# A change to a kernel

A Trainium2 kernel in raw Bass. Each change is traced through the code before it is run; then its result is given, and at the end why.

## The inputs

From the reference program:

~~~python
D_MODEL = 2048
BATCH = 1
SEQ = 256
DEPTH = 2
DEC_BATCH = 8
DEC_SEQ = 8
PAST_LEN = 2048
PAGE_SIZE = 128
N_A = DEPTH // 2
N_B = DEPTH - N_A
CONV_CH = D_MODEL
CONV_W = 3
N_HEADS = 16
N_KV = 4
GRP = N_HEADS // N_KV
HEAD_DIM = D_MODEL // N_HEADS
N_BRANCH = 3
BLK = 64
N_SEL = 16
WINDOW = 512
Q_BLK = 64
ROPE_THETA = 10000.0
EPS = 1e-6
NEG = -1e30
FORCE = 1e3
kernel_name = 'yoco_shortconv_nsa_step'
_drawn_inputs = setup_inputs
def setup_inputs(seed: int = 0) -> dict:
    key = jax.random.key(seed)
    ks = jax.random.split(key, 18)
    n_pages = PAST_LEN // PAGE_SIZE
    n_used = DEC_BATCH * n_pages
    n_pool = n_used + max(1, n_used // 4)
    win_buf = min(WINDOW, PAST_LEN)
    HD = N_HEADS * HEAD_DIM
    def nrm(k, shape, scale=1.0):
        return jax.random.normal(k, shape, jnp.float32) * scale
    return {
        'x_prompt': nrm(ks[0], (BATCH, SEQ, D_MODEL)),
        'x_sample': nrm(ks[1], (DEC_BATCH, DEC_SEQ, D_MODEL)),
        'state_conv': nrm(ks[2], (N_A, DEC_BATCH, CONV_W - 1, CONV_CH)),
        'cache_kv': nrm(ks[3], (n_pool, PAGE_SIZE, 4, N_KV, HEAD_DIM)),
        'state_win': nrm(ks[4], (DEC_BATCH, win_buf, 2, N_KV, HEAD_DIM)),
        'page_table': jax.random.permutation(ks[5], n_pool)[:n_used].reshape(DEC_BATCH, n_pages).astype(jnp.int32),
        'g_a': 1.0 + nrm(ks[6], (N_A, D_MODEL), 0.02),
        'w_in_a': nrm(ks[7], (N_A, D_MODEL, 4 * CONV_CH), D_MODEL ** -0.5),
        'conv_w': nrm(ks[8], (N_A, CONV_W, CONV_CH), CONV_W ** -0.5),
        'w_out_a': nrm(ks[9], (N_A, CONV_CH, D_MODEL), CONV_CH ** -0.5),
        'g_kv': 1.0 + nrm(ks[10], (D_MODEL,), 0.02),
        'w_kv': nrm(ks[11], (D_MODEL, N_BRANCH * 2 * N_KV * HEAD_DIM), D_MODEL ** -0.5),
        'g_k': 1.0 + nrm(ks[12], (N_BRANCH, HEAD_DIM), 0.02),
        'w_cmp': (1.0 + nrm(ks[13], (BLK, 2, N_KV), 0.1)) / BLK,
        'g_b': 1.0 + nrm(ks[14], (N_B, D_MODEL), 0.02),
        'w_qz': nrm(ks[15], (N_B, D_MODEL, 4 * HD + N_BRANCH * N_HEADS), D_MODEL ** -0.5),
        'g_q': 1.0 + nrm(ks[16], (N_B, HEAD_DIM), 0.02),
        'w_out_b': nrm(ks[17], (N_B, HD, D_MODEL), HD ** -0.5),
    }
def setup_inputs(seed=0):
    import zlib
    import numpy as np
    out = dict(_drawn_inputs(seed))
    spreads = {}
    factors = {'cache_kv': 3.613, 'g_kv': 2.858, 'g_k': 4.137, 'w_cmp': 8.0, 'g_b': 8.0, 'g_q': 8.0}
    for name, (base, spread) in spreads.items():
        noise = np.random.default_rng([zlib.crc32(name.encode()), seed]).standard_normal(out[name].shape)
        drawn = base * np.exp(spread * noise) if base else spread * noise
        out[name] = __import__('jax').numpy.asarray(drawn.astype(out[name].dtype))
    for name, factor in factors.items():
        out[name] = (out[name] * factor).astype(out[name].dtype)
    return out
~~~

## The kernel

This version passes the check below. Parts that the changes do not touch are left out, as marked.

~~~python
from contextlib import ExitStack
import numpy as np
import concourse.bass as bass
import concourse.mybir as mybir
F32 = mybir.dt.float32
FR = mybir.dt.float32r
BF16 = mybir.dt.bfloat16
I32 = mybir.dt.int32
ACT = mybir.ActivationFunctionType
ALU = mybir.AluOpType
AX = mybir.AxisListType
P = 128
D = 2048
KT = D // P
NP = 256
B, T = 8, 8
NS = B * T
NT = NP + NS
H, G = 16, 4
R = H // G
HD = 128
PAST, PAGE, BLK, WIN = 2048, 128, 64, 512
N_SEL = 16
NPG = PAST // PAGE
NBK = PAST // BLK
PBK = NP // BLK
MID = NBK - 2
KEEP = N_SEL - 3
EPS = 1e-6
NEG = -1e30
SCALE = HD ** -0.5
UNIT = 256
GATES = 3 * H
WS = 4
WSZ = KT // 4 * UNIT
GK = 2
GSZ = GK * UNIT
GPS = WSZ // GSZ
HS = 4
HALF = KT // 2 // GK
ZS = 2
CS = 2
CPG = 4
TPP = CPG * PAGE // P
GPSQ = NPG // CPG
VS = 5
VSZ = 2 * G * HD
TOK = ((0, P), (P, P), (NP, NS))
class Chain:
    def __init__(self, eng, sem):
        self.eng, self.sem, self.base, self.n = eng, sem, 0, 0
    def __call__(self, ins):
        self.n += 1
        ins.then_inc(self.sem, 1)
        self.eng.wait_ge(self.sem, self.base + self.n)
    def enter(self, i, per):
        self.start, self.per = self.base + self.n, per
        self.base, self.n = i * per + self.start, 0
    def leave(self, trips):
        assert self.n == self.per, (self.n, self.per)
        self.base, self.n = self.start + trips * self.per, 0
T_USES = ([("keys", c, g) for c in range(2) for g in range(G)] + [("probs_win", 0, 0)]
# ... lines 63 to 65 left out
NTU = len(T_USES)
assert NTU % 2 == 0
CHUNKS = 1 + PAST // 512
NSU = CHUNKS + 4
NMU = 12
KEY_USE = (0, 2, 4, 8, 10)
VWIN_USE, VSEL_USE, V_USES = 6, 12, 20
def build(nc, ins, consts, outs, scratch):
# ... lines 74 to 77 left out
    with ExitStack() as ctx:
        def sem(name):
            return ctx.enter_context(nc.semaphore(name))
        ps = ctx.enter_context(nc.psum_tensor("ps", [P, 8, 512], F32))
        def sb(name, *shape, dt=F32):
            return ctx.enter_context(nc.sbuf_tensor(name, [P, *shape], dt))
# ... lines 84 to 96 left out
        WRING = 7168
# ... lines 98 to 101 left out
        BIG = 30720
        big = sb("big", BIG)
        class Region:
            def __init__(self, lo, hi):
                self.at, self.hi = lo, hi
            def take(self, *shape):
                n = int(np.prod(shape))
                v = big[:, self.at:self.at + n]
                self.at += n
                assert self.at <= self.hi, ("region", self.at, self.hi)
                if len(shape) > 1:
                    names = "abcd"[:len(shape)]
                    v = v.rearrange(f"p ({' '.join(names)}) -> p {' '.join(names)}", **dict(zip(names, shape)))
                return v
# ... lines 116 to 119 left out
        VLO = WSZ + 2048
        assert ZS * GSZ <= WSZ and VLO + (VS - 1) * VSZ <= WRING and VLO + VSZ >= WS * WSZ
        vslot = [wring[:, VLO + s * VSZ:VLO + (s + 1) * VSZ].rearrange("p (k c) -> p k c", k=2) for s in range(VS - 1)]
        XLO = BIG - KT * NT
# ... lines 124 to 135 left out
        HEADS = tmp.at
# ... lines 137 to 161 left out
        zS = main.take(3, H, NS)
        oS = main.take(3, B, H * T)
        LATE = main.at
        KTb = main.take(G, 512)
        Pp = KTb.rearrange("p g k -> p (g k)")[:, 0:4 * 384].rearrange("p (a q) -> p a q", a=4)
        S = main.take(WIN + NS + PAST + NS)
        PT = [main.take(4, P) for _ in range(2)]
# ... lines 169 to 174 left out
        vst = main.take(2, 2, HD)
# ... lines 176 to 189 left out
        oTs = late.take(H, NS)
        oadd = late.take(H, NS)
        xst = [late.take(2, NT) for _ in range(2)]
        ysb = [late.take(3, UNIT) for _ in range(2)]
        WN, SL, SN = WIN, WIN + NS, WIN + NS + PAST
        CS_BANKS = (5, 6, 7, 3)
        KT_BANKS, VT_BANKS = (2, 3, 1), (6, 7, 0)
# ... lines 197 to 204 left out
        hi_out, split_out, hn_raw, hn_hid = sem("hi_out"), sem("split_out"), sem("hn_raw"), sem("hn_hid")
# ... lines 206 to 208 left out
        c_out, h_used, e_out, zc_used, b_used, y_out = (sem(n) for n in (
            "c_out", "h_used", "e_out", "zc_used", "b_used", "y_out"))
# ... lines 211 to 213 left out
        dchain, achain = sem("dchain"), sem("achain")
# ... lines 215 to 223 left out
        s_full, s_free, m_full, m_free = sem("s_full"), sem("s_free"), sem("m_full"), sem("m_free")
# ... lines 225 to 229 left out
        ots_out, xst_out, y_full, y_free = sem("ots_out"), sem("xst_out"), sem("y_full"), sem("y_free")
        y_stored = [sem("y_stored0"), sem("y_stored1")]
        U_MIX, U_KV, U_QUERY, U_OUT = 64, 80, 104, 120
        G_Z = U_OUT * HALF
        ZG = 3 * KT // GK
        G_OUT = G_Z + B * ZG
        HDALL = H * HD
        def wload(sp, w, half, col, use, n):
            col = sp.snap(col)
            for q in range(2):
                s, row = (2 * n + q) % WS, (2 * half + q) * D // 4
                sp.wait_ge(split_out, use * HALF + GPS * (q + 1))
                sp.sem_inc(w_asked, 1)
                sp.dma_start(slot[s], w[row:row + D // 4, bass.ds(col, UNIT)]
                             .rearrange("(k p) c -> p k c", p=P)).then_inc(w_full[s], 16)
# ... lines 245 to 262 left out
        NORM_A, MIXED, NORM_KV, NORM_B, GATED = range(1, 6)
        RAWS = (NORM_A, NORM_KV, NORM_B)
        PIECES = KT // GK
        piece = lambda q: slice(GK * q, GK * q + GK)
        def normed(buf):
            return lambda q: [((slice(None), piece(q)), buf[q % len(buf)])]
        def mixed(q):
            return [((slice(None), piece(q)), yT[:, piece(q)])]
        def gated(q):
            return [((slice(None), piece(q), slice(0, NP)), qP[:, piece(q)]),
                    ((slice(None), piece(q), slice(NP, NT)), oTs[:, piece(q)])]
        SMAX, SSUM = 52, 56
        N_CONSTS = 13 + P // (BLK // TPP)
        block = ctx.enter_context(nc.Block())
        @block.sync
        def _(sp):
            sp.dma_start(ident[:], consts["ident"]).then_inc(x_in[0], 16)
            for half in range(2):
                cols = slice(half * D // 2, (half + 1) * D // 2)
                for tt, (t0, n) in enumerate(TOK[:2]):
                    sp.dma_start(xin[:, tt, cols], x_prompt[0, t0:t0 + n, cols]).then_inc(x_in[half], 16)
                sp.dma_start(xin[0:NS, 2, cols], x_sample.rearrange("b t d -> (b t) d")[:, cols]).then_inc(x_in[half], 16)
            sp.dma_start(ones[:], consts["ones"]).then_inc(x_in[1], 16)
            sp.dma_start(vecs[0:16, :], g_a.rearrange("l (k p) -> (l k) p", p=P)).then_inc(misc_in, 16)
# ... lines 287 to 294 left out
            for t, name in ((group, "group"), (causal, "causal"), (cosT, "cosT"), (sinT, "sinT"),
                            (newmask, "newmask"), (winmask, "winmask"), (trif, "tri"), (pcmask, "pcmask"), (pckeep, "pckeep"),
                            (inblk, "inblk")):
                sp.dma_start(t[:] if t is not trif else t, consts[name]).then_inc(consts_in, 16)
            sp.dma_start(ptab[0:1, :], page_table.rearrange("(o b) n -> o (b n)", o=1)).then_inc(consts_in, 16)
            for lo in (0, BLK):
# ... lines 301 to 325 left out
            def window_copy(b):
                sp.dma_start(win_s[bass.ds(b, 1), 0:WIN - T].rearrange("o l c g d -> o (l c g d)"),
                             state_win[bass.ds(b, 1), T:WIN].rearrange("o l c g d -> o (l c g d)")).then_inc(wcopy, 16)
# ... lines 329 to 338 left out
            def zload(i, use):
                u, kk, s = use // 8, use % 8, use % ZS
                col = sp.snap(i * UNIT + (1 + u) * HDALL)
                sp.wait_ge(split_out, i * ZG + (G_Z + WS * GPS - ZS + use + 1))
                sp.dma_start(zslot[s], w_qz[0, kk * GK * P:(kk + 1) * GK * P, bass.ds(col, UNIT)]
                             .rearrange("(k p) c -> p k c", p=P)).then_inc(z_full[s], 16)
            def vload(i, use, first, window, chunk, part, which):
# ... lines 346 to 350 left out
                if first and s == VS - 1:
                    sp.wait_ge(x1_store, 16)
                    sp.wait_ge(hn_out, PIECES * NORM_B)
                srcs = []
                for k in range(2):
# ... lines 356 to 365 left out
            def gload(i, u):
                row = sp.snap(i * 2 + u * H)
                if u or not isinstance(i, int):
                    sp.wait_ge(gb_used, i * 3 + u)
                sp.dma_start(gbc, gates_dram[bass.ds(row, 2), :].rearrange("(o h) t -> o h t", o=1)
                             .to_broadcast([P, 2, NT])).then_inc(gb_full, 16)
# ... lines 372 to 387 left out
                    if n < 4:
                        zload(i, 20 + n)
                    if n == 4:
                        gload(i, 2)
                    vload(i, VSEL_USE + n, False, False, n // 2, n % 2, 1)
            main_step(0, True)
            with sp.Fori(1, B) as i:
                main_step(i, False)
            def out_load(i, n, first):
                if first and n == 0:
                    sp.wait_ge(m_full, B * NMU + 1)
                if first and n == 1:
                    sp.wait_ge(ots_out, 1)
                    sp.dma_start(xT, x1_dram.rearrange("p (k t) -> p k t", k=KT)).then_inc(x1_back, 16)
                for q in range(2):
                    s, row, col = (2 * n + q) % WS, (2 * (n % 2) + q) * D // 4, i * 4 * UNIT + n // 2 * UNIT
                    sp.wait_ge(split_out, G_OUT + (i * 8 + n) * HALF + GPS * (q + 1))
                    sp.dma_start(slot[s], w_out_b[0, row:row + D // 4, col:col + UNIT]
                                 .rearrange("(k p) c -> p k c", p=P)).then_inc(w_full[s], 16)
            for i in range(2):
                for n in range(8):
                    out_load(i, n, i == 0)
            sp.wait_ge(wcopy, 16 * B)
            sp.wait_ge(cs_store, 32)
            sp.wait_ge(x1_store, 16)
# ... lines 413 to 416 left out
        def _(pool):
# ... lines 418 to 432 left out
            def rest_of(g, raw, h):
                pool.wait_ge(hi_out, g + 1)
                nc.gpsimd.tensor_tensor(w_lo[:, h], raw, as_f32(w_hi[:, h]), ALU.subtract).then_inc(split_out, 1)
            def split(g, raw, h):
                pool.wait_ge(w_used, g + 1)
                pool.sem_inc(w_asked, 1)
                nc.gpsimd.tensor_scalar(w_hi[:, h], raw, 1.0, 0.0, ALU.mult, ALU.add).then_inc(hi_out, 1)
                rest_of(g, raw, h)
            def rests(lo, hi):
                with pool.Fori(lo * HALF // (WS * GPS), hi * HALF // (WS * GPS)) as j:
                    for g in range(WS * GPS):
                        rest_of(j * (WS * GPS) + g, slot[g // GPS][:, g % GPS * GK:(g % GPS + 1) * GK, :], g % HS)
# ... lines 445 to 448 left out
            def zsplit(i, n):
                pool.wait_ge(z_full[n % ZS], i * (16 * ZG // ZS) + 16 * (n // ZS + 1))
                split(i * ZG + (G_Z + n), zslot[n % ZS], n % HS)
            def stage_sample(i):
                nc.gpsimd.tensor_copy(vcst, vcT[:, bass.ds(i, 1)].rearrange("p o g n -> p (o g) n")).then_inc(st_sample, 1)
                nc.gpsimd.tensor_copy(kcst, kcT[:, bass.ds(i, 1)].rearrange("p o g n -> p (o g) n")).then_inc(st_sample, 1)
                nc.gpsimd.tensor_copy(qSb, qS[:, bass.ds(i, 1), :].rearrange("p o c -> p (o c)")).then_inc(st_sample, 1)
            def step(i, more):
                pool.wait_ge(m_full, i * NMU + 1)
                nc.gpsimd.tensor_copy(qst, qP[:, bass.ds(i * 2, 2), :]).then_inc(st_prompt, 1)
                for br in range(2):
                    nc.gpsimd.tensor_copy(vst[:, br], vts[:, br, 0:2, bass.ds(i // 2 * HD, HD)]).then_inc(st_prompt, 1)
                nc.gpsimd.tensor_copy(pvst[0:PBK, :], pcV[0:PBK, bass.ds(i // 2, 1), :].rearrange("p o d -> p (o d)")).then_inc(st_prompt, 1)
                for n in range(HS, 20):
# ... lines 463 to 465 left out
                if more:
                    pool.wait_ge(s_full, i * NSU + CHUNKS)
                    stage_sample(i + 1)
                    for n in range(ZG, ZG + HS):
# ... lines 470 to 493 left out
        def _(pe):
            def mm(out, lhsT, rhs, start=True, stop=True, **kw):
                return nc.tensor.matmul(out, lhsT, rhs, start=start, stop=stop, **kw)
            def tr(out, in_):
                n = in_.shape[0]
                return nc.tensor.transpose(out, in_, ident[0:n, 0:n])
# ... lines 500 to 509 left out
            pe.wait_ge(tpa_free, 8)
            tr(ps[:, 0, 0:100], vecs[0:100, :]).then_inc(vec_full, 1)
            for kt in range(KT):
                last = tr(ps[:, 1, kt * 2 * B:(kt + 1) * 2 * B], stin[0:2 * B, kt * P:(kt + 1) * P])
            last.then_inc(vec_full, 1)
            def sum_partitions(n, bank):
                for q in range(4):
                    pe.wait_ge(sum_out, 4 * (n - 1) + q + 1)
                    last = mm(ps[:, bank, 0:NT], ones[:], ssum[:, q, :], start=q == 0, stop=q == 3)
                last.then_inc(sum_full, 1)
            sum_partitions(1, 4)
            def products(out, w, x, start, stop):
                (wh, wl), (xh, xl) = w, x
                mm(out, wh, xh, start=start, stop=False, skip_group_check=True)
                mm(out, wh, xl, start=False, stop=False, skip_group_check=True)
                return mm(out, wl, xh, start=False, stop=stop, skip_group_check=True)
            def granule(g, k, c):
                return w_hi[:, g % HS, k, c], w_lo[:, g % HS, k, c]
            def split_wait(g):
                pe.wait_ge(split_out, g + (WS * GPS + 1))
            def half_unit(g0, bank, half, filled=0, aside=None):
                for g in range(HALF):
                    split_wait(g0 + g)
# ... lines 533 to 582 left out
            def head_sums(q):
                pe.wait_ge(sqr_out, 2 + q + 1)
                mm(ps[:, 4, 0:NT], ones[:], sq[:, 0, :])
                mm(ps[:, 5, 0:NT], ones[:], sq[:, 1, :]).then_inc(hs_full, 1)
# ... lines 587 to 648 left out
            with pe.Fori(0, B) as i:
                t_at = [0]
                def t_bank(known_free=False):
                    n = t_at[0]
                    t_at[0] += 1
                    if not known_free:
                        pe.wait_ge(t_free, i * NTU + n + 1)
                    return 4 + n % 2
                def t_emptied(kind, c, g):
                    pe.wait_ge(t_free, i * NTU + T_USES.index((kind, c, g)) + 3)
                def m_bank(n):
                    pe.wait_ge(m_free, i * NMU + n)
                def z_part(part):
                    u, kk = part // 8, part % 8
                    if kk == 0:
                        pe.wait_ge(zu_free, i * 3 + (1 if u == 2 else 0) + 1)
                    split_wait(i * ZG + (G_Z + part))
                    for t in range(2):
                        for k in range(GK):
                            kt = kk * GK + k
                            last = products(ps[:, 2 * (u % 2) + t, 0:NT], granule(part, k, slice(t * P, (t + 1) * P)),
                                            (hn_hi[:, kt, :], hn_lo[:, kt, :]), kt == 0, kt == KT - 1)
                    last.then_inc(w_used, 1)
                def keys(c, g):
                    for h in range(2):
                        use = KEY_USE[c] + h
                        if g == 0:
                            pe.wait_ge(v_full[use % VS], i * (32 * V_USES // VS) + 32 * (use // VS + 1))
                    bank = t_bank()
                    for p in range(4):
                        last = tr(ps[:, bank, p * P:(p + 1) * P], vslot[(KEY_USE[c] + p // 2) % VS][:, p % 2, g * HD:(g + 1) * HD])
                        if g == G - 1 and p == 1:
                            last.then_inc(v_used, 1)
                    last.then_inc(t_full, 1)
                def scores(c):
                    pe.wait_ge(s_free, i * NSU + c + 1)
                    for g in range(G):
                        t_emptied("keys", c, g)
                        last = mm(ps[32 * g:32 * g + 32, 6, :], qSb[:, 32 * g:32 * g + 32], KTb[:, g, :])
                        if g == 0:
                            last.then_inc(v_used, 1)
                    last.then_inc(s_full, 1)
                def pv(use, probs, start, last_chunk=False):
                    for p in range(4):
                        s = (use + p // 2) % VS
                        if p == 3 and last_chunk:
                            t_emptied("probs_new", 0, 0)
                        if p % 2 == 0:
                            pe.wait_ge(v_full[s], i * (32 * V_USES // VS) + 32 * ((use + p // 2) // VS + 1))
                        for g in range(G):
                            last = mm(ps[32 * g:32 * g + 32, 7, 0:HD], probs[:, p, 32 * g:32 * g + 32],
                                      vslot[s][:, p % 2, g * HD:(g + 1) * HD], start=start and p == 0, stop=False, skip_group_check=True)
                        if p % 2 == 1:
                            last.then_inc(v_used, 1)
                def pv_new(br):
                    for g in range(G):
                        last = mm(ps[32 * g:32 * g + 32, 7, 0:HD], PTn[0:NS, br, 32 * g:32 * g + 32],
                                  vts[0:NS, br, 2, g * HD:(g + 1) * HD], start=False, stop=True, skip_group_check=True)
                    last.then_inc(m_full, 1)
                def prompt_scores(qt, t):
                    pe.wait_ge(s_free, i * NSU + CHUNKS + qt * 2 + t + 1)
                    nk = (qt + 1) * P
                    for br in range(2):
                        last = mm(ps[:, 6, br * 256:br * 256 + nk], qst[:, t, qt * P:(qt + 1) * P],
                                  kTs[:, br, bass.ds(i // 2, 1), 0:nk].rearrange("p o k -> p (o k)"))
                    last.then_inc(s_full, 1)
                for g in range(G):
# ... lines 716 to 726 left out
                    if g == 1:
                        m_bank(2)
                        pe.wait_ge(p_ready, i + 1)
                        mm(ps[:, 7, 0:NBK], group[:], pcm).then_inc(m_full, 1)
                    if g == 2:
                        m_bank(3)
# ... lines 733 to 735 left out
                    if g == 3:
                        m_bank(4)
                        tr(ps[0:NBK, 7, 0:P], pcm).then_inc(m_full, 1)
                pe.wait_ge(pv_out, 1)
                scores(0)
# ... lines 741 to 753 left out
                last.then_inc(t_full, 1)
                tr(ps[0:NS, 7, 0:P], S[:, WN:WN + NS]).then_inc(m_full, 1)
                for c in range(2, CHUNKS):
                    for g in range(G):
# ... lines 758 to 775 left out
                for c in range(5):
                    if c < 4:
                        pe.wait_ge(sexp_out, i * 5 + (c + 1 if c < 3 else 5))
                    bank = t_bank(c == 4)
                    if c < 4:
# ... lines 781 to 792 left out
                    pe.wait_ge(pp_ready, i * 3 + qt + 1)
                    bank = t_bank()
                    for a in range(4):
                        last = tr(ps[:, bank, a * P:(a + 1) * P], Sp[:, qt, a, kt * P:(kt + 1) * P])
                    last.then_inc(t_full, 1)
                pe.wait_ge(pp_ready, i * 3 + 3)
                bank = t_bank()
                for t in range(2):
                    for qt in range(2):
                        last = tr(ps[0:PBK, bank, (t * 2 + qt) * P:(t * 2 + qt + 1) * P], pcs[:, qt * 2 + t, :])
                last.then_inc(t_full, 1)
                for br in range(2):
                    m_bank(10 + br)
                    if br == 0:
                        t_emptied("prompt", 2, 0)
                    for t in range(2):
                        a = 2 * t + br
                        mm(ps[:, 7, t * NP:(t + 1) * NP], vst[:, br, 0, :], Pp[:, a, 0:NP], stop=False, skip_group_check=True)
                        last = mm(ps[:, 7, t * NP + P:(t + 1) * NP], vst[:, br, 1, :], Pp[:, a, NP:NP + P], start=False, skip_group_check=True)
                    last.then_inc(m_full, 1)
                m_bank(12)
                t_emptied("prompt_cmp", 0, 0)
                for t in range(2):
                    last = mm(ps[:, 7, t * NP:(t + 1) * NP], pvst[0:PBK, :], pcTp[0:PBK, t, :])
                last.then_inc(m_full, 1)
                assert t_at[0] == NTU
            pe.wait_ge(m_free, B * NMU + 1)
            pe.wait_ge(zu_free, B * 3 + 1)
            for br in (1, 2):
                for b in range(B):
                    last = tr(ps[:, 2 * (br - 1) + b // 4, b % 4 * P:(b % 4 + 1) * P], oS[:, br, b, :])
            last.then_inc(os_full, 1)
            with pe.Fori(0, 2) as i:
                for n in range(8):
                    u, half = n // 2, n % 2
                    if half == 0:
                        pe.wait_ge(y_free, i * 4 + u + 1)
                    for g in range(HALF):
                        split_wait(i * 32 + (G_OUT + n * HALF + g))
                        if u == 0:
                            pe.wait_ge(hn_out, PIECES * (GATED - 1) + HALF * half + g + 1)
                        for tt, (t0, nt) in enumerate(TOK):
                            for k in range(GK):
# ... lines 836 to 848 left out
        def _(dve):
# ... lines 850 to 859 left out
            def rest(q, n, src):
                dve.wait_ge(hn_hid, PIECES * (n - 1) + q + 1)
                for d, x in src(q):
                    ins = v.tensor_tensor(hn_lo[d], x, as_f32(hn_hi[d]), ALU.subtract)
                ins.then_inc(hn_out, 1)
            def scale_rows(n, gcol, buf):
                for q in range(PIECES + 2):
                    if q >= 2:
                        rest(q - 2, n, normed(buf))
                    if q >= PIECES:
                        continue
                    if q >= len(buf):
                        dve.wait_ge(hn_out, PIECES * (n - 1) + q - len(buf) + 1)
                    for kt in range(GK * q, GK * q + GK):
                        ins = v.scalar_tensor_tensor(out=buf[q % len(buf)][:, kt % GK, :], in0=xT[:, kt, :],
                                                     scalar=vecT[:, gcol + kt:gcol + kt + 1], in1=rstd, op0=ALU.mult, op1=ALU.mult)
                    ins.then_inc(hn_raw, 1)
            def sum_squares(n, q):
                dve.wait_ge(sq_out, 4 * (n - 1) + q + 1)
                v.tensor_reduce(ssum[:, bass.ds(q, 1), :].rearrange("p o t -> p (o t)"),
                                xsq[:, bass.ds(q * 4, 4), :].rearrange("p k t -> p t k"), AX.X, ALU.add).then_inc(sum_out, 1)
            def norm(n, bank, gcol, filling):
                dve.wait_ge(sum_full, n)
                v.tensor_scalar(rstd, ps[:, bank, 0:NT], 1.0 / D, EPS, ALU.mult, ALU.add).then_inc(var_out, 1)
                dve.wait_ge(sd_out, n)
                link(v.reciprocal(rstd, rstd))
                scale_rows(filling, gcol, hnf)
# ... lines 887 to 895 left out
            with dve.Fori(0, B) as i:
                link.enter(i, 14)
                def group(q):
                    pages = pg[q % CS]
                    dve.wait_ge(pg_full[q % CS], i * (16 * CPG * GPSQ // CS) + 16 * CPG * (q // CS + 1))
                    x = pages.rearrange("p t (c d) -> p (t c) d", d=HD)
                    link(v.tensor_tensor(x, x, wc[:].rearrange("p t c -> p (t c)").unsqueeze(2).to_broadcast([P, TPP * 2 * G, HD]), ALU.mult))
                    link(v.tensor_tensor(pages[:, 0:2], pages[:, 0:2], pages[:, 2:4], ALU.add))
                    v.tensor_tensor(pages[:, 0], pages[:, 0], pages[:, 1], ALU.add).then_inc(pg_summed, 1)
                group(0)
                group(1)
                done = lambda u: dve.wait_ge(w_used, (i * 8 + (1 + 2 * u + 2)) * HALF)
                done(1)
                dve.wait_ge(c_out, i + 1)
# ... lines 910 to 942 left out
                dve.wait_ge(zc_used, i + 1 + 1)
                v.tensor_tensor(yT[:, bass.ds(i * 2, 2), :], bc, ez, ALU.mult).then_inc(y_out, 1)
                dve.wait_ge(pg_used, i * GPSQ + (CS + GPSQ))
                v.tensor_copy(kcT[:, bass.ds(i, 1)].rearrange("p o g n -> p (o g n)"), ps[:, 6, 0:G * NBK]).then_inc(kc_out, 1)
# ... lines 947 to 949 left out
            with dve.Fori(0, 2) as i:
                for u in range(4):
                    dve.wait_ge(w_used, (i * 8 + (1 + U_MIX + 2 * u + 2)) * HALF)
                    x = xT[:, bass.ds(i * 8 + 2 * u, 2), :]
                    v.tensor_tensor(x, x, ps[:, 2 * (u % 2):2 * (u % 2) + 2, 0:NT], ALU.add).then_inc(x1_out, 1)
                    if u % 2 == 1:
                        sum_squares(2, i * 2 + u // 2)
# ... lines 957 to 975 left out
                    def before(gp=gp):
                        if gp == 0:
                            dve.wait_ge(kcp_out, i + 1)
                            dve.wait_ge(kt_full, i * 3 + 1)
# ... lines 980 to 1008 left out
            PER_MAIN = 28
            with dve.Fori(0, B) as i:
                link.enter(i, PER_MAIN)
                st = lambda a, n=1: stat[:, a:a + n]
                def m_copy(n, out, in_):
                    dve.wait_ge(m_full, i * NMU + n + 1)
                    v.tensor_copy(out, in_).then_inc(m_free, 1)
                    dve.wait_ge(m_free, i * NMU + n + 1)
                def negmax(a, src):
                    link(v.tensor_reduce(st(a), src, AX.X, ALU.max, negate=True))
                    return v.tensor_scalar(st(a), st(a), SCALE, None, ALU.mult)
                def normalise(a, probs):
                    link(v.reciprocal(st(a + 2), st(a + 1)))
                    return v.tensor_scalar(probs, probs, st(a + 2), None, ALU.mult)
                def output(n, br, total):
                    link(v.reciprocal(total, total))
                    dve.wait_ge(m_full, i * NMU + n + 1)
                    v.tensor_scalar(oS[:, br, bass.ds(i, 1), :].rearrange("p o c -> p (o c)"), ps[:, 7, 0:HD], total, None, ALU.mult).then_inc(m_free, 1)
                def z_unit(u):
                    dve.wait_ge(ze_out, i * 3 + u + 1)
                    dve.wait_ge(gb_full, i * 48 + 16 * (u + 1))
                    v.scalar_tensor_tensor(out=ezm, in0=ezm, scalar=1.0, in1=gbc, op0=ALU.add, op1=ALU.mult).then_inc(gb_used, 1)
                    dve.wait_ge(gb_used, i * 3 + u + 1)
                    link(v.reciprocal(ezm, ezm))
                    bank = 2 * (u % 2)
                    v.tensor_tensor(zgP[:, u], ezm[:, :, 0:NP], ps[:, bank:bank + 2, 0:NP], ALU.mult)
                    v.tensor_tensor(zS[:, u, bass.ds(i * 2, 2), :], ezm[:, :, NP:NT], ps[:, bank:bank + 2, NP:NT], ALU.mult).then_inc(zu_free, 1)
                def s_wait(n):
                    dve.wait_ge(s_full, i * NSU + n + 1)
                def sel_scores(c):
                    s_wait(c)
                    lo = 8 * (c - 1)
                    v.tensor_tensor(S[:, SL + lo * BLK:SL + (lo + 8) * BLK].rearrange("p (n l) -> p n l", l=BLK),
                                    ps[:, 6, :].rearrange("p (n l) -> p n l", l=BLK),
                                    bmask[:, lo:lo + 8].unsqueeze(2).to_broadcast([P, 8, BLK]), ALU.add).then_inc(s_free, 1)
                    dve.wait_ge(s_free, i * NSU + c + 2)
                    end = lo * BLK + 8 * BLK + (NS if c == 4 else 0)
                    link(v.tensor_reduce(st(SMAX + c - 1), S[:, SL + lo * BLK:SL + end], AX.X, ALU.max))
# ... lines 1047 to 1057 left out
                v.tensor_tensor(S[:, 0:T], ps[:, 6, 0:T], winmask[:], ALU.add)
                v.tensor_copy(S[:, T:WIN], ps[:, 6, T:WIN]).then_inc(s_free, 1)
                dve.wait_ge(s_free, i * NSU + 2)
                m_copy(5, oS[:, 0, bass.ds(i, 1), :].rearrange("p o c -> p (o c)"), ps[:, 7, 0:H * T])
                negmax(3, S[:, 0:WIN + NS]).then_inc(wexp_in, 1)
# ... lines 1063 to 1070 left out
                link(v.tensor_reduce(bmask[:, 1:1 + MID], gt, AX.X, ALU.add))
                v.tensor_scalar(bmask[:, 1:1 + MID], bmask[:, 1:1 + MID], float(KEEP), NEG, ALU.is_ge, ALU.mult).then_inc(rank_out, 1)
                dve.wait_ge(rank_out, i + 1)
                sel_scores(1)
# ... lines 1075 to 1083 left out
                def prompt_scores(qt, t):
                    s_wait(CHUNKS + 2 * qt + t)
                    bank = ps[:, 6, :].rearrange("p (a k) -> p a k", a=2)
                    if qt:
                        v.tensor_copy(Sp[:, qt, 2 * t:2 * t + 2, 0:P], bank[:, :, 0:P])
                    v.tensor_tensor(Sp[:, qt, 2 * t:2 * t + 2, qt * P:(qt + 1) * P], bank[:, :, qt * P:(qt + 1) * P],
                                    causal[:].unsqueeze(1).to_broadcast([P, 2, P]), ALU.add).then_inc(s_free, 1)
                def prompt_max(qt):
                    dve.wait_ge(s_free, i * NSU + CHUNKS + 2 * qt + 3)
                    link(v.tensor_reduce(st(16 + 4 * qt, 4), Sp[:, qt, :, 0:(qt + 1) * P], AX.X, ALU.max, negate=True))
                    v.tensor_scalar(st(16 + 4 * qt, 4), st(16 + 4 * qt, 4), SCALE, None, ALU.mult).then_inc(pexp_in, 1)
                def prompt_scale(qt):
                    dve.wait_ge(pexp_out, i * 3 + qt + 1)
                    link(v.reciprocal(st(32 + 4 * qt, 4), st(24 + 4 * qt, 4)))
                    a = Sp[:, qt, :, 0:(qt + 1) * P]
                    v.tensor_tensor(a, a, st(32 + 4 * qt, 4).unsqueeze(2).to_broadcast([P, 4, (qt + 1) * P]), ALU.mult).then_inc(pp_ready, 1)
                prompt_scores(0, 0)
                prompt_scores(0, 1)
# ... lines 1102 to 1107 left out
                pcs4 = pcs.rearrange("p (q t) n -> p q t n", t=2)
                v.tensor_tensor(pcs4, ps[:, 7, 0:4 * PBK].rearrange("p (q t n) -> p q t n", q=2, t=2), mask(pcmask), ALU.add).then_inc(m_free, 1)
                dve.wait_ge(m_free, i * NMU + 9)
                prompt_max(1)
# ... lines 1112 to 1115 left out
                prompt_scale(1)
                dve.wait_ge(pexp_out, i * 3 + 3)
                link(v.tensor_reduce(st(44, 4), pcs, AX.X, ALU.add))
                link(v.reciprocal(st(48, 4), st(44, 4)))
                link(v.tensor_tensor(pcs, pcs, four(st(48, 4)), ALU.mult))
                v.tensor_tensor(pcs4, pcs4, mask(pckeep), ALU.mult).then_inc(pp_ready, 1)
                dve.wait_ge(sexp_out, i * 5 + 5)
                link(v.tensor_reduce(st(7), st(SSUM, 5), AX.X, ALU.add))
                output(9, 1, st(7))
                o = qP[:, bass.ds(i * 2, 2), :]
                for n, br in ((10, 1), (11, 2), (12, 0)):
                    dve.wait_ge(m_full, i * NMU + n + 1)
                    pso = ps[:, 7, :].rearrange("p (t q) -> p t q", t=2)
                    v.tensor_tensor(o if n == 10 else otmp, zgP[:, br], pso, ALU.mult).then_inc(m_free, 1)
                    dve.wait_ge(m_free, i * NMU + n + 1)
                    if n > 10:
                        link(v.tensor_tensor(o, o, otmp, ALU.add))
            link.leave(B)
            hbt = lambda a: a.rearrange("p h (b s) -> p b h s", s=T)
            dve.wait_ge(os_full, 1)
            for br in range(3):
                ins = None
                for b in range(B):
                    o3 = hbt(oTs if br == 0 else oadd)[:, b]
                    o = oS[:, 0, b, :] if br == 0 else ps[:, 2 * (br - 1) + b // 4, b % 4 * P:(b % 4 + 1) * P]
                    ins = v.tensor_tensor(o3, o.rearrange("p (h s) -> p h s", s=T), hbt(zS[:, br])[:, b], ALU.mult)
                link(ins)
                if br == 1:
                    link(v.tensor_tensor(oTs, oTs, oadd, ALU.add))
            v.tensor_tensor(oTs, oTs, oadd, ALU.add).then_inc(ots_out, 1)
            dve.wait_ge(ots_out, 1)
            for q in range(PIECES):
                rest(q, GATED, gated)
        @block.scalar
        def _(act):
            s = nc.scalar
            link = Chain(act, achain)
            for kt in range(1, KT, 2):
                act.wait_ge(tp_full, kt + 1)
                s.copy(xT[:, kt, :], ps[:, kt % 8, 0:NT]).then_inc(tpa_free, 1)
            def lead_w(i, before, lo, hi):
                for g in range(lo, hi):
                    if g % GPS == 0:
                        act.wait_ge(w_full[g // GPS % WS], i * (16 * 32 // (WS * GPS)) + 16 * ((before + g) // (WS * GPS) + 1))
                    act.wait_ge(w_used, i * 32 + (before + g + 1))
                    s.copy(w_hi[:, g % HS], slot[g // GPS % WS][:, g % GPS * GK:(g % GPS + 1) * GK, :]).then_inc(hi_out, 1)
            def lead(n, src, ready=None, beside=lambda q: None):
                for q in range(PIECES):
                    if ready:
                        act.wait_ge(ready[0], ready[1] + q + 1)
                    for d, x in src(q):
                        ins = s.copy(hn_hi[d], x)
                    ins.then_inc(hn_hid, 1)
                    beside(q)
            def raws(n):
                return hn_raw, PIECES * RAWS.index(n)
            def square(q):
                s.activation(xsq[:, bass.ds(q * 4, 4), :], xT[:, bass.ds(q * 4, 4), :], ACT.Square).then_inc(sq_out, 1)
            def norm(n):
                act.wait_ge(var_out, n)
                s.activation(rstd, rstd, ACT.Sqrt).then_inc(sd_out, 1)
            for q in range(4):
                act.wait_ge(tpd_free, 2 * q + 2)
                act.wait_ge(tpa_free, 2 * q + 2)
                square(q)
            lead_w(0, 0, 0, HS)
            norm(1)
            lead(NORM_A, normed(hnf), raws(NORM_A))
            with act.Fori(0, B) as i:
                lead_w(i, 0, HS, 12)
                act.wait_ge(w_used, (i * 8 + (1 + 2)) * HALF)
                act.wait_ge(w2_done, 2)
                act.wait_ge(h_used, i + 1)
                s.copy(csb, ps[:, 0:2, 0:NT]).then_inc(c_out, 1)
                lead_w(i, 0, 12, 28)
                act.wait_ge(w_used, (i * 8 + (1 + 6)) * HALF)
                act.wait_ge(y_out, i + 1)
                s.activation(ez, ps[:, 0:2, 0:NT], ACT.Exp, scale=-1.0).then_inc(e_out, 1)
                lead_w(i, 0, 28, 32 + HS)
                act.wait_ge(pg_used, i * GPSQ + (CS + GPSQ))
                s.copy(vcT[:, bass.ds(i, 1)].rearrange("p o g n -> p (o g n)"), ps[:, 7, 0:G * NBK]).then_inc(vc_out, 1)
            act.wait_ge(w_used, HS + U_MIX * HALF)
            lead(MIXED, mixed, (y_out, 1))
            with act.Fori(0, 2) as i:
                at = U_MIX * HALF
                lead_w(i, at, HS, 20)
                act.wait_ge(x1_out, i * 4 + 4)
                square(i * 2)
                lead_w(i, at, 20, 32 + HS)
                act.wait_ge(x1_out, i * 4 + 6)
                square(i * 2 + 1)
            norm(2)
            at = U_KV * HALF
            lead(NORM_KV, normed(hnf), raws(NORM_KV), lambda q: lead_w(0, at, q + 2, q + 3) if q >= 2 else None)
            for n in range(4):
# ... lines 1211 to 1216 left out
            def squares(q, use, bank):
                act.wait_ge(w_used, use * HALF)
                act.wait_ge(rope_out, q + 1)
                s.copy(raw, ps[:, bank:bank + 2, 0:NT])
                s.activation(sq, ps[:, bank:bank + 2, 0:NT], ACT.Square).then_inc(sqr_out, 1)
            def root(q):
                act.wait_ge(hv_out, q + 1)
                s.activation(rs, rs, ACT.Sqrt).then_inc(hsd_out, 1)
# ... lines 1225 to 1281 left out
                def empty(lo, hi):
                    for n in range(lo, hi):
                        if T_USES[n][0] == "probs_win":
                            act.wait_ge(rank_out, i + 1)
                        empty_t(act, s.copy, n, i)
                def exp_z(u):
                    act.wait_ge(w_used, i * ZG + (HS + G_Z + 8 * u + 8))
                    act.wait_ge(zu_free, i * 3 + u + 1)
                    s.activation(ezm, ps[:, 2 * (u % 2):2 * (u % 2) + 2, 0:NT], ACT.Exp, scale=-1.0).then_inc(ze_out, 1)
                def exp_prompt(qt):
                    act.wait_ge(pexp_in, i * 3 + qt + 1)
                    for a in range(4):
                        x = Sp[:, qt, a, 0:(qt + 1) * P]
                        ins = s.activation(x, x, ACT.Exp, bias=st(16 + 4 * qt + a), scale=SCALE, accum_out=st(24 + 4 * qt + a))
                    ins.then_inc(pexp_out, 1)
# ... lines 1297 to 1311 left out
                empty(21, 22)
                exp_prompt(0)
                empty(22, 23)
                exp_z(2)
                empty(23, 24)
                exp_prompt(1)
                empty(24, 25)
                act.wait_ge(pexp_in, i * 3 + 3)
                s.activation(pcs, pcs, ACT.Exp, scale=SCALE).then_inc(pexp_out, 1)
                empty(25, NTU)
            act.wait_ge(m_free, B * NMU + 1)
            act.wait_ge(w_used, HS + G_OUT)
            act.wait_ge(ots_out, 1)
            lead(GATED, gated)
            for n in range(8):
                act.wait_ge(y_full, n + 1)
                if n >= 2:
                    act.wait_ge(y_stored[n % 2], 32 * (n // 2))
                for tt, (t0, nt) in enumerate(TOK):
                    ins = s.copy(ysb[n % 2][0:nt, tt, :], ps[0:nt, 3 * (n % 2) + tt, 0:UNIT])
                ins.then_inc(y_free, 1)
                act.wait_ge(y_free, 2 + n + 1)
                cols = slice(n * UNIT, (n + 1) * UNIT)
                act.dma_start(y_p[0, :, cols].rearrange("(t p) c -> p t c", p=P), ysb[n % 2][:, 0:2, :]).then_inc(y_stored[n % 2], 16)
                act.dma_start(y_s[:, :, cols].rearrange("b t c -> (b t) c"), ysb[n % 2][0:NS, 2, :]).then_inc(y_stored[n % 2], 16)
_INS = ['x_prompt', 'x_sample', 'state_conv', 'cache_kv', 'state_win', 'page_table', 'g_a', 'w_in_a', 'conv_w', 'w_out_a',
        'g_kv', 'w_kv', 'g_k', 'w_cmp', 'g_b', 'w_qz', 'g_q', 'w_out_b']
_OUTS = [(1, NP, D), (B, T, D), (1, 1, 2, D), (1, B, 2, D), (1, NP, 4, G, HD), (B, T, 4, G, HD), (1, NP, 2, G, HD),
         (B, WIN, 2, G, HD)]
def tables():
# ... lines 1342 to 1344 left out
    pos = np.concatenate([np.arange(NP), np.tile(PAST + np.arange(T), B)]).astype(f)
# ... lines 1346 to 1353 left out
    return {
# ... lines 1355 to 1359 left out
        "cosT": np.tile(np.cos(ang), (2, 1)).astype(f),
# ... lines 1361 to 1363 left out
        "tri": np.tile((j[None] < j[:, None]).astype(f)[None], (P, 1, 1)),
# ... lines 1365 to 1367 left out
def kernel(**inputs):
# ... lines 1369 to 1371 left out
    arrays, ins = {}, []
    for name in _INS:
        a = np.ascontiguousarray(inputs[name])
        arrays[f"in_{name}"] = a
        ins.append(nc.dram_tensor(f"in_{name}", a.shape, mybir.dt.from_np(a.dtype), kind="ExternalInput").ap())
    consts = {}
    for name, a in tables().items():
        arrays[f"table_{name}"] = a
        consts[name] = nc.dram_tensor(f"table_{name}", a.shape, F32, kind="ExternalInput").ap()
    outs = [nc.dram_tensor(f"out_{n}", shape, F32, kind="ExternalOutput").ap() for n, shape in enumerate(_OUTS)]
    scratch = [nc.dram_tensor("gates", (GATES, NT), F32, kind="Internal").ap(),
               nc.dram_tensor("x1", (P, KT * NT), F32, kind="Internal").ap()]
# ... lines 1384 to 1387 left out
~~~

## The check

Each version is built for the chip and then run in the instruction-level simulator with its race detector on. The run must end, and the outputs must be finite and agree with the reference within bounds. A version can fail by a data race, a semaphore race, a deadlock, NaN or inf, wrong values, a read of memory that it has not written, or a refusal by the build. The simulator fills memory that was never written with NaN and refuses most reads of bytes that still belong to an earlier tile.

## Change 1, to the kernel above

~~~diff
--- before.py
+++ after.py
@@ -397,7 +397,7 @@
                 if first and n == 0:
                     sp.wait_ge(m_full, B * NMU + 1)
                 if first and n == 1:
-                    sp.wait_ge(ots_out, 1)
+                    sp.wait_ge(ots_out, 4)
                     sp.dma_start(xT, x1_dram.rearrange("p (k t) -> p k t", k=KT)).then_inc(x1_back, 16)
                 for q in range(2):
                     s, row, col = (2 * n + q) % WS, (2 * (n % 2) + q) * D // 4, i * 4 * UNIT + n // 2 * UNIT
@@ -802,15 +802,17 @@
                         last = tr(ps[0:PBK, bank, (t * 2 + qt) * P:(t * 2 + qt + 1) * P], pcs[:, qt * 2 + t, :])
                 last.then_inc(t_full, 1)
                 for br in range(2):
-                    m_bank(10 + br)
                     if br == 0:
+                        m_bank(10)
                         t_emptied("prompt", 2, 0)
+                    else:
+                        pe.wait_ge(s_free, i * NSU + NSU + 1)
                     for t in range(2):
                         a = 2 * t + br
-                        mm(ps[:, 7, t * NP:(t + 1) * NP], vst[:, br, 0, :], Pp[:, a, 0:NP], stop=False, skip_group_check=True)
-                        last = mm(ps[:, 7, t * NP + P:(t + 1) * NP], vst[:, br, 1, :], Pp[:, a, NP:NP + P], start=False, skip_group_check=True)
+                        mm(ps[:, 7 - br, t * NP:(t + 1) * NP], vst[:, br, 0, :], Pp[:, a, 0:NP], stop=False, skip_group_check=True)
+                        last = mm(ps[:, 7 - br, t * NP + P:(t + 1) * NP], vst[:, br, 1, :], Pp[:, a, NP:NP + P], start=False, skip_group_check=True)
                     last.then_inc(m_full, 1)
-                m_bank(12)
+                m_bank(11)
                 t_emptied("prompt_cmp", 0, 0)
                 for t in range(2):
                     last = mm(ps[:, 7, t * NP:(t + 1) * NP], pvst[0:PBK, :], pcTp[0:PBK, t, :])
@@ -820,7 +822,7 @@
             pe.wait_ge(zu_free, B * 3 + 1)
             for br in (1, 2):
                 for b in range(B):
-                    last = tr(ps[:, 2 * (br - 1) + b // 4, b % 4 * P:(b % 4 + 1) * P], oS[:, br, b, :])
+                    last = tr(ps[:, 4 + 2 * (br - 1) + b // 4, b % 4 * P:(b % 4 + 1) * P], oS[:, br, b, :])
             last.then_inc(os_full, 1)
             with pe.Fori(0, 2) as i:
                 for n in range(8):
@@ -1125,26 +1127,30 @@
                 o = qP[:, bass.ds(i * 2, 2), :]
                 for n, br in ((10, 1), (11, 2), (12, 0)):
                     dve.wait_ge(m_full, i * NMU + n + 1)
-                    pso = ps[:, 7, :].rearrange("p (t q) -> p t q", t=2)
+                    pso = ps[:, 6 if n == 11 else 7, :].rearrange("p (t q) -> p t q", t=2)
                     v.tensor_tensor(o if n == 10 else otmp, zgP[:, br], pso, ALU.mult).then_inc(m_free, 1)
                     dve.wait_ge(m_free, i * NMU + n + 1)
                     if n > 10:
                         link(v.tensor_tensor(o, o, otmp, ALU.add))
             link.leave(B)
-            hbt = lambda a: a.rearrange("p h (b s) -> p b h s", s=T)
             dve.wait_ge(os_full, 1)
-            for br in range(3):
-                ins = None
-                for b in range(B):
-                    o3 = hbt(oTs if br == 0 else oadd)[:, b]
-                    o = oS[:, 0, b, :] if br == 0 else ps[:, 2 * (br - 1) + b // 4, b % 4 * P:(b % 4 + 1) * P]
-                    ins = v.tensor_tensor(o3, o.rearrange("p (h s) -> p h s", s=T), hbt(zS[:, br])[:, b], ALU.mult)
-                link(ins)
-                if br == 1:
-                    link(v.tensor_tensor(oTs, oTs, oadd, ALU.add))
-            v.tensor_tensor(oTs, oTs, oadd, ALU.add).then_inc(ots_out, 1)
-            dve.wait_ge(ots_out, 1)
+            def gate(q):
+                heads, cols = slice(4 * q, 4 * q + 4), slice(4 * q * T, (4 * q + 4) * T)
+                for br in range(3):
+                    for hb in range(2):
+                        bs = slice(4 * hb, 4 * hb + 4)
+                        o = oS[:, 0, bs, cols] if br == 0 else ps[:, 4 + 2 * (br - 1) + hb, :].rearrange("p (b c) -> p b c", b=4)[:, :, cols]
+                        z, out = (a.rearrange("p h (b s) -> p b h s", s=T)[:, bs] for a in (zS[:, br, heads], (oadd if br else oTs)[:, heads]))
+                        ins = v.tensor_tensor(out, o.rearrange("p b (h s) -> p b h s", s=T), z, ALU.mult)
+                    link(ins)
+                    if br == 1:
+                        link(v.tensor_tensor(oTs[:, heads], oTs[:, heads], oadd[:, heads], ALU.add))
+                v.tensor_tensor(oTs[:, heads], oTs[:, heads], oadd[:, heads], ALU.add).then_inc(ots_out, 1)
+                dve.wait_ge(ots_out, q + 1)
+            gate(0)
             for q in range(PIECES):
+                if q % 2 == 0 and q // 2 < 3:
+                    gate(q // 2 + 1)
                 rest(q, GATED, gated)
         @block.scalar
         def _(act):
@@ -1162,13 +1168,13 @@
             def lead(n, src, ready=None, beside=lambda q: None):
                 for q in range(PIECES):
                     if ready:
-                        act.wait_ge(ready[0], ready[1] + q + 1)
+                        act.wait_ge(*ready(q))
                     for d, x in src(q):
                         ins = s.copy(hn_hi[d], x)
                     ins.then_inc(hn_hid, 1)
                     beside(q)
             def raws(n):
-                return hn_raw, PIECES * RAWS.index(n)
+                return lambda q: (hn_raw, PIECES * RAWS.index(n) + q + 1)
             def square(q):
                 s.activation(xsq[:, bass.ds(q * 4, 4), :], xT[:, bass.ds(q * 4, 4), :], ACT.Square).then_inc(sq_out, 1)
             def norm(n):
@@ -1195,7 +1201,7 @@
                 act.wait_ge(pg_used, i * GPSQ + (CS + GPSQ))
                 s.copy(vcT[:, bass.ds(i, 1)].rearrange("p o g n -> p (o g n)"), ps[:, 7, 0:G * NBK]).then_inc(vc_out, 1)
             act.wait_ge(w_used, HS + U_MIX * HALF)
-            lead(MIXED, mixed, (y_out, 1))
+            lead(MIXED, mixed, lambda q: (y_out, q + 2))
             with act.Fori(0, 2) as i:
                 at = U_MIX * HALF
                 lead_w(i, at, HS, 20)
@@ -1321,8 +1327,7 @@
                 empty(25, NTU)
             act.wait_ge(m_free, B * NMU + 1)
             act.wait_ge(w_used, HS + G_OUT)
-            act.wait_ge(ots_out, 1)
-            lead(GATED, gated)
+            lead(GATED, gated, lambda q: (ots_out, q // 2 + 1))
             for n in range(8):
                 act.wait_ge(y_full, n + 1)
                 if n >= 2:
~~~

### Trace

1. The hunks, in order.
 - SP `out_load`: `ots_out` threshold 1 becomes 4 before the load of `xT`.
 - PE prompt PV: `br == 0` keeps `m_bank(10)` and bank 7. `br == 1` waits on `s_free` and writes bank 6. The compressed part waits `m_bank(11)` instead of `m_bank(12)`.
 - PE final transposes of `oS`: banks 0..3 become 4..7.
 - DVE: use 11 is read from bank 6. The gating becomes `gate(q)`, four heads at a time, interleaved with `rest`. `ots_out` counts 1..4.
 - ACT: `lead` takes a function for its wait. `raws`, MIXED and GATED are adapted, and the separate `ots_out` wait goes.

2. Count bases.
 - NSU = 5 + 4 = 9. `scores(c)` waits `s_free` at i*9 + c + 1, so there is one initial credit.
 - After DVE empties score use c, it waits i*9 + c + 2 itself.
 - `m_copy(n)` waits `m_free` at i*12 + n + 1 after its own increment, so `m_free` also has one credit. After use n it stands at i*12 + n + 1.

3. Can use 11 overwrite live scores in bank 6? The new wait is `s_free` at i*9 + 10. The last score use is number 8, `prompt_scores(1, 1)`, whose emptying brings the count to i*9 + 10. For i = 0 that is 10, for i = 3 it is 37, for i = 7 it is 73. The copy under `if qt` precedes the incrementing add on the in-order DVE. PE had also waited for `pp_ready` at i*3 + 3, which DVE raises after those reads. So the wait cannot hang and bank 6 is empty.

4. Can the next trip write bank 6 before DVE has read use 11? `scores(0)` of trip i+1 waits only `s_free` at (i+1)*9 + 1 = i*9 + 10, already met, so that wait gives no protection. PE passes `m_bank(2)` before it, however, at g == 1: `m_free` at (i+1)*12 + 2. Reaching that needs all twelve emptyings of trip i. Uses 10, 11 and 12 are emptied by DVE in that order, so the read of bank 6 is complete. All nine counted score uses come after the start of that sequence. Lines 716 to 726 are left out; with NSU = 9 taken up by five chunks and four prompt scores, the printed counts leave no other score use there.

5. Bank 7 for use 12: `m_bank(11)` waits i*12 + 11, reached when use 10 is freed. The last bank 7 data before use 12 is use 10, since 11 now sits in 6. DVE may be reading bank 6 while PE writes bank 7, which is a different bank and so no collision by the Trainium skill's page on PSUM. Apart from one initial credit, `m_full` increments all come from PE, whose matmuls complete in program order, and DVE waits i*12 + 11, 12, 13 for uses 10, 11, 12. `6 if n == 11 else 7` matches `7 - br` for br 1.

6. Accumulation in bank 6: for each t, a starting matmul covers 256 columns, then `start=False` adds to the upper 128. The t = 1 start clears the bank's bits after t = 0 is finished, and its own second matmul follows with its columns freshly set. Values are the same as in bank 7.

7. Staging: `vst` and `qst` are rewritten by Pool after `m_full` at (i+1)*12 + 1, which needs use 12 of trip i, issued after all `vst` reads. Dropping `m_bank(11)` before use 11 does not touch that. `Pp` was already waited for by `t_emptied("prompt", 2, 0)` under br 0.

8. Final transposes into banks 4..7.
 - Banks 4 and 5 belong to `t_bank`. `t_emptied("prompt_cmp", 0, 0)` covers the last use, as `empty(25, NTU)` runs to the end: index NTU - 1 plus 3 gives NTU + 2, with two initial credits. Every transpose bank is then emptied, whichever engine did it.
 - Bank 6 (use 11) and bank 7 (use 12) are covered by `pe.wait_ge(m_free, B * NMU + 1)`, that is 97.
 - `oS` for br 1 and 2 was written by DVE before its `m_free` increments, so the same wait orders it.

9. Do output matmuls meet `gate` reads? ACT empties `3 * (n % 2) + tt`, so unit 0 uses banks 0..2 and unit 1 uses 3..5. Unit 0 may now run while DVE still reads 4..7, but the banks are disjoint. Banks 0..2 last held z units, and `zu_free` at 25 covers those. Unit 1 touches 4 and 5, but unit 0 waits `hn_out` at 32 + 4*1 + 3 + 1 = 40, so all eight `rest` calls and hence `gate(3)` are finished. Lines 836 to 848 are left out; anything there needing `xT` depends on a load behind `ots_out` 4.

10. `gate` by shapes.
 - For q = 1: heads 4..7, cols 32..63. `oS[:, 0, bs, cols]` is [P, 4, 32], split to [P, 4, 4, 8]. The PSUM view is b = 4 by c = 128, cut to 32 columns, also [P, 4, 4, 8].
 - `oTs[:, heads]` is [P, 4, 64], viewed as [P, 8, 4, 8], cut by `bs` to [P, 4, 4, 8]. `zS[:, br, heads]` likewise.
 - For b = 5: hb = 1, bank 5 or 7, slot 1. The transposes put it at `4 + 2*(br-1) + 1`, offset 1*P. They agree.
 - Is a pattern of three free dims legal for `tensor_tensor`? The skill's page on DVE scalar operands describes its layout as three 3-D patterns. `pcs4`, a p q t n view, already goes through it. Each operation has only one PSUM input.

11. Hazards inside `gate`: br 0 writes `oTs` and links, br 1 writes `oadd` and links, the sum links, br 2 rewrites `oadd` after that sum has completed, and the last sum raises `ots_out` and is waited for. Two halves share one link, but write disjoint bytes on an in-order engine. `link.leave(B)` has already set the base, so 16 later links in place of 4 are plain counting. Loop links stay at 28.

12. Coverage order. DVE runs gate 0, gate 1, rest 0, rest 1, gate 2, rest 2, rest 3, gate 3, rest 4..7. Piece q uses heads 2q and 2q+1, needing gate q//2. Piece 7 needs gate 3, done before rest 4. ACT waits `ots_out` at q//2 + 1: 1, 1, 2, 2, 3, 3, 4, 4. While it reads earlier heads DVE writes later ones, so the bytes are disjoint. `qP` was completed before gate 0.

13. Cycle check: rest 0 needs `hn_hid` from ACT piece 0, which needs `ots_out` 1, already given by gate 0. ACT piece 6 needs gate 3, which follows rest 3, which needs only ACT piece 3. SP blocks at n = 1 for `ots_out` 4; neither DVE nor ACT needs that load to reach gate 3, and n = 0 weights are already asked for. No cycle.

14. `xT` reload: it may overlie `main` storage. Four increments mean every read of `oS`, `zS` and `oadd` is over. `oTs` and `qP` are still read by `rest` and `lead` afterwards, as they were before with the load behind the single increment; their bytes have not moved, and PE's and Pool's uses of `main` ended before `os_full`. Lines 470 to 493 of Pool are left out; a threshold there cannot be read.

15. ACT rewiring: MIXED was 1 + q + 1 and is q + 2. `raws` gives PIECES*index + q + 1 as before. The removed `ots_out` wait is replaced by piece 0's wait at 1. `hn_hi` is still protected by `w_used` at HS + G_OUT. A NORM_B caller lies in omitted lines; the `RAWS` tuple suggests `raws`.

16. Weighing: no fault was found in the printed lines. The riskiest new access is PE's write of bank 6 for use 11 against the next `scores(0)`, closed by `m_bank(2)`. Second is unit 0 running beside gates, closed by disjoint banks and the `hn_out` waits. The forecast is that the version passes, with the unseen lines as remaining risk.

Verdict before the run: it passes the check (chance of passing: 88 in 100).

### Result

The version passed the check.

## Why change 1 passed

A near version failed with a data race:

~~~text
PsumBankConflict: PSUM bank conflict (core 0): DVE READ(ps) and the earlier PE WRITE(ps) both use PSUM bank 0, partitions 0-31, and nothing orders them: the earlier instruction is PE instruction #11027 and engine DVE is only synchronized with PE instructions through #11005.
Prior Instruction I-7418 :  PE Matmult out=[dt.float32@ps_set:[[4096, 128], [1, 256]]] in=[dt.float32r@w_hi_set+768:[[2048, 128], [1, 256]], dt.float32r@hn_hi_set+960:[[5120, 128], [1, 128]]] start_tensor_calc=False stop_tensor_calc=False tile_size=(128, 128) tile_position=(0, 0) 
[cut]
~~~

From that version to this one:

~~~diff
--- before.py
+++ after.py
@@ -823,5 +823,5 @@
             for br in (1, 2):
                 for b in range(B):
-                    last = tr(ps[:, 2 * (br - 1) + b // 4, b % 4 * P:(b % 4 + 1) * P], oS[:, br, b, :])
+                    last = tr(ps[:, 4 + 2 * (br - 1) + b // 4, b % 4 * P:(b % 4 + 1) * P], oS[:, br, b, :])
             last.then_inc(os_full, 1)
             with pe.Fori(0, 2) as i:
@@ -1140,5 +1140,5 @@
                     for hb in range(2):
                         bs = slice(4 * hb, 4 * hb + 4)
-                        o = oS[:, 0, bs, cols] if br == 0 else ps[:, 2 * (br - 1) + hb, :].rearrange("p (b c) -> p b c", b=4)[:, :, cols]
+                        o = oS[:, 0, bs, cols] if br == 0 else ps[:, 4 + 2 * (br - 1) + hb, :].rearrange("p (b c) -> p b c", b=4)[:, :, cols]
                         z, out = (a.rearrange("p h (b s) -> p b h s", s=T)[:, bs] for a in (zS[:, br, heads], (oadd if br else oTs)[:, heads]))
                         ins = v.tensor_tensor(out, o.rearrange("p b (h s) -> p b h s", s=T), z, ALU.mult)
~~~

The risky spot is the overlap that `gate` creates. DVE now runs gate 0, gate 1, rest 0, rest 1, gate 2, and so on. PE starts output unit 0 as `hn_out` rises, while gates 2 and 3 have yet to read the transposed `oS` from PSUM.

Unit 0 writes banks 0 to 2, by ACT's `3 * (n % 2) + tt`. In the near version the transposes lay in banks 0 to 3. Its message names a PE matmul into bank 0 reading `hn_hi_set+960`, which is kt 3, piece 1, and `w_hi_set+768`, granule slot 1, k 1. That piece is released by `rest(1)`, and the next DVE work is `gate(2)`, so the unordered read is likely its bank 0 operand.

`ps[:, 4 + 2 * (br - 1) + b // 4, ...]` and the matching read move the data to banks 4 to 7. Unit 1 does use banks 3 to 5, but unit 0's second half first waits for `hn_out` 32 + 4 + 3 + 1 = 40, after every gate.

The deciding rule is the Trainium skill's PSUM rule, which the message applies: two engines may not use one bank and quadrant unordered. In the kernel before the change, all gating preceded the first `rest`, so no output matmul could start during the reads.

On a chip. No chip run of this version is shown, and a pass in the simulator leaves that open.

The trace in hindsight. The forecast was right. Step 9 decided it: unit 0 in banks 0 to 2 beside gate reads in 4 to 7, and unit 1 held back by `hn_out` 40. Recounted: `s_free` 10, 37 and 73; `zu_free` 25; 16 links against 4; ACT waits 1, 1, 2, 2, 3, 3, 4, 4.

Steps 4, 14 and 15 rest partly on left-out lines: 716 to 726 for other bank 6 uses, Pool's later uses of `main`, and the NORM_B caller. The pass settles those for the simulator. Step 16 ranked the bank 6 reuse above unit 0 beside the gates, although the near version broke at the latter.

To carry over. When a stage that read PSUM all at once is split so that its consumer starts after the first piece, list the banks the later pieces still read and check that the consumer's matmuls write others, or wait for the last piece.
